# A change to a kernel

A Trainium2 kernel in raw Bass. Each change is traced through the code before it is run; then its result is given, and at the end why.

## The inputs

From the reference program:

~~~python
D_MODEL = 1024
BATCH = 1
SEQ = 512
DEPTH = 2
DEC_BATCH = 8
DEC_SEQ = 4
PAST_LEN = 1024
PAGE_SIZE = 128
N_A_LAYERS = DEPTH // 2
N_B_LAYERS = DEPTH - N_A_LAYERS
CHUNK = 128
A_WIDTH = 3 * D_MODEL // 4
A_GROUPS = 4
A_GROUP_DIM = A_WIDTH // A_GROUPS
MEM_TOKENS = 256
MEM_HEADS = 4
MEM_HEAD_DIM = 64
MEM_WIDTH = MEM_HEADS * MEM_HEAD_DIM
HEAD_DIM = 64
NSA_HEADS = A_WIDTH // HEAD_DIM
NSA_KV_HEADS = 4
GQA_GROUP = NSA_HEADS // NSA_KV_HEADS
NSA_WIDTH = NSA_HEADS * HEAD_DIM
KV_WIDTH = NSA_KV_HEADS * HEAD_DIM
N_BRANCH = 3
CMP_BLOCK = 32
CMP_STRIDE = 16
CMP_RATIO = CMP_BLOCK // CMP_STRIDE
CMP_HIDDEN = 2 * HEAD_DIM
SEL_BLOCK = 64
SEL_TOPK = 16
WINDOW = 512
SEL_Q_BLOCK = 32
ROPE_THETA = 500000.0
ROPE_DIM = HEAD_DIM // 4
D_FF = 4 * D_MODEL
DEEPNORM_ALPHA = (2.0 * DEPTH) ** 0.25
DEEPNORM_BETA = (8.0 * DEPTH) ** -0.25
LN_EPS = 1e-5
NEG = -1e30
FORCE_BONUS = 1e4
kernel_name = "yoco_gmlp_nsa_memory_decoder_step"
~~~

The reference program's inputs, by name, type and shape:

~~~text
x_prompt: float32 [1, 512, 1024]
x_sample: float32 [8, 4, 1024]
cache_cmp_kv: float32 [80, 128, 2, 4, 64]
cache_slc_kv: float32 [80, 128, 2, 4, 64]
cache_win_kv: float32 [8, 512, 2, 4, 64]
cache_mem_kv: float32 [2, 8, 256, 2, 4, 64]
page_table: int32 [8, 8]
mem_prompt: float32 [1, 256, 1024]
w_in_a: float32 [1, 1024, 1792]
ln_v_g: float32 [1, 768]
ln_v_b: float32 [1, 768]
w_spatial: float32 [1, 4, 128, 128]
b_spatial: float32 [1, 4, 128]
w_out_a: float32 [1, 1024, 1024]
w_in_b: float32 [1, 1024, 1060]
w_out_b: float32 [1, 1024, 1024]
w_kv_shared: float32 [1024, 1536]
cmp_pe: float32 [32, 2, 64]
w_phi1: float32 [32, 2, 64, 128]
w_phi2: float32 [2, 128, 64]
w_mem_kv: float32 [2, 1024, 512]
ln1_g: float32 [2, 1024]
ln1_b: float32 [2, 1024]
ln2_g: float32 [2, 1024]
ln2_b: float32 [2, 1024]
w_up: float32 [2, 1024, 4096]
w_down: float32 [2, 4096, 1024]
~~~

## The kernel

This version passes the check below. Parts that the changes do not touch are left out, as marked.

~~~python
from contextlib import ExitStack
import numpy as np
import concourse.bass as bass
from concourse import mybir
F32 = mybir.dt.float32
F32R = mybir.dt.float32r
I32 = mybir.dt.int32
ACT = mybir.ActivationFunctionType
ALU = mybir.AluOpType
AX = mybir.AxisListType.X
P = 128
D = 1024
# ... lines 13 to 21 left out
HD = 64
NH, NG, GQ = 12, 4, 3
FF = 4096
MEM = 256
PAST, PAGE = 1024, 128
STRIDE = 16
NSTR = PAST // STRIDE
# ... lines 29 to 33 left out
SCALE = HD ** -0.5
NEG = -1e30
QROWS = NG * GQ * DEC
C_ID, C_ONE, C_CAUS, C_CMP, C_VAL = 0, 128, 256, 768, 896
# ... lines 38 to 40 left out
SLOT = 2048
# ... lines 42 to 107 left out
def build(nc, w, o, scratch):
    with ExitStack() as ctx:
# ... lines 110 to 118 left out
        def sem(name):
            return ctx.enter_context(nc.semaphore(name))
        ps = ctx.enter_context(nc.psum_tensor("ps", [P, 8, 512], F32))
# ... lines 122 to 140 left out
        lnp = sb("lnp", [P, 76])
        kc_s = sb("kc_s", [P, NB, 2, NSTR])
        vc_s = sb("vc_s", [NSTR, NB, NG * HD])
        pe_bias = sb("pe_bias", [P, 2])
# ... lines 145 to 159 left out
        xc_hi = sb("xc_hi", [P, 2 * 8 * 512], F32R, at=addr["arena"])
        xc_lo = sb("xc_lo", [P, 2 * 8 * 512], F32R, at=addr["arena"] + 4 * 8192)
        phi_hi = sb("phi_hi", [P, 2 * SLOT], F32R, at=addr["resid"])
        phi_lo = sb("phi_lo", [P, 2 * SLOT], F32R, at=addr["sum1"])
        phi_raw = sb("phi_raw", [P, 2 * SLOT], F32, at=addr["w_raw"])
        small_rows = sb("small_rows", [P, 2 * NB * QROWS], F32, at=addr["q_bd"])
# ... lines 166 to 171 left out
        ident = cst[:, C_ID:C_ID + P]
        ones = cst[:, C_ONE:C_ONE + P]
        def region(t, at, *shape, parts=P):
            n = int(np.prod(shape))
            v = t[0:parts, at:at + n]
            names = "abcd"[:len(shape)]
            if len(shape) == 1:
                return v
            return v.rearrange(f"p ({' '.join(names)}) -> p {' '.join(names)}",
                               **{x: s for x, s in zip(names[:-1], shape[:-1])})
        stage_end = sem("stage_end")
        consts_in = sem("consts_in")
# ... lines 184 to 197 left out
        def meet(eng, stage):
            eng.drain().then_inc(stage_end, 1)
            eng.wait_ge(stage_end, 4 * (stage + 1))
# ... lines 201 to 229 left out
        def split_lo(dve, s1, par, n):
            dve.wait_ge(hi_ready, s1)
            nc.vector.tensor_tensor(w_lo[:, par, 0:n], w_raw[:, par, 0:n], w_hi[:, par, 0:n].bitcast(F32),
                                    ALU.subtract).then_inc(split_ready, 1)
        def act_split(act, s):
            if s < N_SLOTS:
                split_hi(act, s % 2, loaded(s), tiles_through(s - 2) if s >= 2 else None, slot_n(s))
# ... lines 237 to 309 left out
        def act_square(act, src, par, ready, ready_at, ln, step, cols=slice(0, TOK)):
# ... lines 311 to 313 left out
        def pool_sums(pool, src, par, ready, ready_at, ln, step, cols=slice(0, TOK)):
# ... lines 315 to 325 left out
        def pe_ln_first(pe):
            for b, v, done in ((4, sum1, sum1_done), (6, sum2, sum2_done)):
                pe.wait_ge(done, sums_at(0) + KA)
# ... lines 329 to 331 left out
        def pe_ln_half(pe, j, half):
            steps = LN_STEPS[j + 1] - (0 if half else TAIL[j])
            for b, v, done in ((4, sum1, sum1_done), (6, sum2, sum2_done)):
                pe.wait_ge(done, sums_at(j + 1) + steps)
# ... lines 336 to 342 left out
        def act_std(act, n, cols):
            act.wait_ge(var_ready, n)
            nc.scalar.activation(tmp[:, 0, cols], tmp[:, 0, cols], ACT.Sqrt, bias=cst[:, C_EPS:C_EPS + 1]).then_inc(std_ready, 1)
        def dve_var(dve, n, used, n_feat, cols, banks):
# ... lines 347 to 350 left out
            nc.vector.scalar_tensor_tensor(out=tmp[:, 0, cols].rearrange("p (h t) -> p h t", t=HALF), in0=ps[:, banks, 0:HALF],
                                           scalar=1.0 / n_feat, in1=tmp[:, 1, cols].rearrange("p (h t) -> p h t", t=HALF),
                                           op0=ALU.mult, op1=ALU.subtract).then_inc(var_ready, 1)
# ... lines 354 to 430 left out
        def act_norm(act, j, half, m):
            cols = cols_of(half)
            act.wait_ge(scaled, KA + half_no(j, half) + m + 1)
            nc.scalar.activation(x_tile(x_hi, m)[:, cols] if j < 3 else resid[:, m, cols], resid[:, m, cols], ACT.Identity,
                                 bias=lnp[:, 16 * j + 8 + m:16 * j + 9 + m]).then_inc(ln_hi, 1)
        def act_tail(act, j):
# ... lines 437 to 443 left out
            if nxt is not None:
                act_split(act, nxt)
# ... lines 446 to 450 left out
            if nxt is not None:
                act_split(act, nxt + 1)
# ... lines 453 to 459 left out
            if j < 3:
                for m in range(KD):
                    act.wait_ge(ln_lo, half_no(j, 1) + m + 1)
                    r = resid[:, m, cols_of(1)]
                    nc.scalar.activation(r, r, ACT.Identity, bias=lnp[:, 16 * j + 8 + m:16 * j + 9 + m]).then_inc(ln_whole, 1)
        def pool_tail(pool, j):
# ... lines 466 to 468 left out
            for half in range(2):
                pool.wait_ge(mean_ready, stat_no(j, half))
                for m in range(KD):
                    r = resid[:, m, cols_of(half)]
                    nc.gpsimd.tensor_tensor(r, r, mean[:, cols_of(half)], ALU.subtract).then_inc(centred, 1)
# ... lines 474 to 476 left out
            if j < 3:
                for m in range(KD):
                    pool.wait_ge(ln_lo, half_no(j, 0) + m + 1)
                    r = resid[:, m, cols_of(0)]
                    nc.gpsimd.tensor_scalar(r, r, lnp[:, 16 * j + 8 + m:16 * j + 9 + m], None, ALU.add).then_inc(ln_whole, 1)
        def dve_norm(dve, j, half, between=None):
            cols = cols_of(half)
            for m in range(KD + 2):
                if m == 4 and between is not None:
                    between()
                if m < KD:
                    r = resid[:, m, cols]
                    dve.wait_ge(centred, KA + half_no(j, half) + m + 1)
                    nc.vector.scalar_tensor_tensor(out=r, in0=r, scalar=lnp[:, 16 * j + m:16 * j + m + 1],
                                                   in1=rstd[:, cols], op0=ALU.mult, op1=ALU.mult).then_inc(scaled, 1)
                if m >= 2 and j < 3:
                    n = m - 2
                    dve.wait_ge(ln_hi, half_no(j, half) + n + 1)
                    nc.vector.scalar_tensor_tensor(out=x_tile(x_lo, n)[:, cols], in0=resid[:, n, cols],
                                                   scalar=lnp[:, 16 * j + 8 + n:16 * j + 9 + n],
                                                   in1=x_tile(x_hi, n)[:, cols].bitcast(F32), op0=ALU.add,
                                                   op1=ALU.subtract).then_inc(ln_lo, 1)
# ... lines 499 to 521 left out
        def each(eng, count, body, last_apart, first_apart=False):
            if first_apart:
                body(0, True, False)
            with eng.Fori(int(first_apart), count - 1 if last_apart else count) as i:
# ... lines 526 to 616 left out
        def dve_mlp(dve, l):
            for h in range(2):
                s0, t0, q0 = MLP_W[l] + 16 * h, MLP_T[l] + 24 * h, 32 * l + 16 * h
                def up(i, first, last):
                    for e in range(2):
                        if not (first and e == 0):
                            split_lo(dve, s0 + e + 2 + 2 * i, (s0 + e + 1) % 2, SLOT)
                        for n in range(2):
# ... lines 625 to 628 left out
                            nc.vector.tensor_tensor(h_lo[:, j, :], sq[:, n:n + 1, :], h_hi[:, j, :].bitcast(F32),
                                                    ALU.subtract).then_inc(h_lo_ready, 1)
# ... lines 631 to 692 left out
        small_in = sem("small_in")
        pages_in = sem("pages_in")
        phi1_in = sem("phi1_in")
        phi1_b_in = sem("phi1_b_in")
        cmp_in = [sem("cmp_in_even"), sem("cmp_in_odd")]
        rows_ready = sem("rows_ready")
        turned = sem("turned")
        turned_act = sem("turned_act")
        turned_dve = sem("turned_dve")
        params_turned = sem("params_turned")
        params_read = sem("params_read")
        hidden = sem("hidden")
        gelued = sem("gelued")
        blocks = sem("blocks")
        blocks_read = sem("blocks_read")
        phi_hi_ready = sem("phi_hi_ready")
# ... lines 709 to 714 stand in the diff
        def phi_tiles(t):
            return t[:, :].rearrange("p (l c n) -> p l c n", c=2, n=P)
        def xc_group(t, c, s):
            at = 4096 * c + 512 * s
            return t[:, at:at + 512]
        def load_phi1(eng, dst, done):
            for e in range(2):
# ... lines 722 to 733 stand in the diff
                    src = w["cmp_pe"].rearrange("(l e) c d -> e c l d", e=2)[e, c]
                    sp.dma_start(pe_rows[16 * c:16 * c + 16, HD * e:HD * e + HD], src).then_inc(small_in, 16)
            row = 0
            for l in range(2):
                for name in ("ln1_g", "ln1_b", "ln2_g", "ln2_b"):
                    sp.dma_start(ln_rows[row:row + 8, :], w[name][l].rearrange("(k p) -> k p", p=P)).then_inc(small_in, 16)
                    row += 8
            for name in ("ln_v_g", "ln_v_b"):
                sp.dma_start(ln_rows[row:row + KA, :], w[name][0].rearrange("(k p) -> k p", p=P)).then_inc(small_in, 16)
# ... lines 743 to 751 stand in the diff
                sp.dma_start(pages_s[:, b:b + 1], bass.AP(pt.tensor, pt.offset + 8 * b, [[1, 8], [0, 16], [1, 1]])
                             ).then_inc(pages_in, 16)
        N_SMALL = 16 * (8 + 2 + 4 + 2)
        PHI1_ONCE = 16 * 4
        cmp_rows_dram = w["cache_cmp_kv"].rearrange("n (a s) c h d -> (n a) (s c h d)", s=STRIDE)
        def pool_stage0(pool):
            pool.wait_ge(rows_ready, 1)
# ... lines 759 to 768 stand in the diff
                                             bass.IndirectOffsetOnAxis(rows_c[:, q:q + 1], 0)).then_inc(cmp_in[q % 2], 16)
        def turn_read(n):
            if n < 64:
                return turned_dve, n + 1
            return (turned_dve, 64 + (n - 64) // 2 + 1) if n % 2 == 0 else (turned_act, 64 + (n - 64) // 2 + 1)
        def pe_turn_group(pe, raw, n, n_str, first_wait):
            c, s = n // 8 % 2, n % 8
            at = raw[0:n_str, 0:STRIDE * ROW].rearrange("p (s e x) -> p s e x", s=8, e=2)
            if n - 4 >= first_wait:
# ... lines 778 to 784 stand in the diff
            c, s = n // 8 % 2, n % 8
# ... lines 786 to 794 stand in the diff
                    act.wait_ge(hidden, n // 8 - 1)
                act.wait_ge(turned, n + 1)
                for src, hi, _ in turn_views(n):
                    ins = nc.scalar.activation(hi, src, ACT.Copy)
                ins.then_inc(turned_act, 1)
        def dve_turn_lo(dve, n0, n1):
            for n in range(n0, n1):
                if n % 8 == 0 and n >= 16:
                    dve.wait_ge(hidden, n // 8 - 1)
                dve.wait_ge(turned_act, n + 1)
                for src, hi, lo in turn_views(n):
                    ins = nc.vector.tensor_tensor(lo, src, hi.bitcast(F32), ALU.subtract)
                ins.then_inc(turned_dve, 1)
        def pe_hidden_split(pe, q, c, between):
            if q:
                pe.wait_ge(gelued, 2 * (q - 1) + c + 1)
# ... lines 811 to 820 stand in the diff
                between(s)
        def act_gelu_split(act, q, c):
            act.wait_ge(hidden, 2 * q + c + 1)
# ... lines 824 to 832 stand in the diff
                for s in range(8):
                    n = 64 + 8 * c + s
                    if n % 2 != (who == "act"):
                        continue
                    eng.wait_ge(turned, n + 1)
                    for e in range(2):
                        for hp in range(2):
                            src = ps[HD * hp:HD * hp + HD, 2 + n % 4, 64 * e:64 * (e + 1)].rearrange("p (g n) -> p g n", g=2)
                            to = dst[HD * e:HD * e + HD, c, s, :].rearrange("p (g h n) -> p g h n", g=2, h=2)[:, :, hp, :]
                            ins = nc.scalar.activation(to, src, ACT.Copy) if who == "act" else nc.vector.tensor_copy(to, src)
                    ins.then_inc(turned_act if who == "act" else turned_dve, 1)
        def pe_compress_hidden(pe, q, src, wts, n0, n_seq, n_str):
            for c in range(2):
# ... lines 846 to 848 left out
                cols = NG * n_seq * n_str
                out = ps[:, 6 + c, 0:cols]
                out1 = out.rearrange("p (a n) -> p a n", n=n_str)[:, :, 0:n_str - 1]
# ... lines 852 to 854 left out
                for s in range(8):
                    nxt = src[:, c, s, :].rearrange("p (a n) -> p a n", n=n_str)[:, :, 1:n_str]
# ... lines 857 to 859 left out
        def act_compress_gelu(act, q, dst, cols, cs=(0, 1)):
            for c in cs:
# ... lines 862 to 864 left out
                nc.scalar.activation(dst[:, c, 0:cols], ps[:, 6 + c, 0:cols], ACT.Gelu_apprx_tanh,
                                     bias=pe_bias[:, c:c + 1]).then_inc(gelued, 1)
        def pe_compress_out(pe, q, src, n_seq, n_str):
            pe.wait_ge(gelued, 2 * q + 2)
            if q:
                pe.wait_ge(blocks_read, q)
            per = n_seq * n_str
            for h in range(NG):
                e, pr = h % 2, h // 2
                nc.tensor.matmul(ps[HD * e:HD * e + HD, 0, pr * per:(pr + 1) * per], phi2[:, 0, :],
                                 src[:, 0, h * per:(h + 1) * per], start=True, stop=True)
            for b in range(n_seq):
                for h in range(NG):
                    at = h * per + b * n_str
                    mm = nc.tensor.matmul(ps[0:n_str, 1, (b * NG + h) * HD:(b * NG + h + 1) * HD],
# ... lines 880 to 958 stand in the diff
                                            ALU.mult, ALU.add).then_inc(rows_ready, 1)
                    dve_split(dve, 0)
                    dve_split(dve, 1)
                if q:
                    dve.wait_ge(blocks, q)
                    b = 2 * (q - 1)
                    nc.vector.tensor_copy(kc_s[:, b:b + 2, :, :].rearrange("p b g n -> p g b n"),
                                          ps[:, 0, 0:256].rearrange("p (g b n) -> p g b n", g=2, b=2))
                    nc.vector.tensor_copy(vc_s[:, b:b + 2, :],
                                          ps[0:NSTR, 1, :].rearrange("p (b x) -> p b x", b=2)).then_inc(blocks_read, 1)
            meet(dve, 0)
        rows_in = sem("rows_in")
        x_turned = sem("x_turned")
        x_read = sem("x_read")
        x_hi_ready = sem("x_hi_ready")
        mem_hi_ready = sem("mem_hi_ready")
        operands_ready = sem("operands_ready")
        x_rows = region(xalt, 0, 5, D)
        m_rows = region(xalt, 5 * D, 2, D)
        m_hi, m_lo = h_lo[:, 0:4, :].rearrange("p a t -> p (a t)"), h_lo[:, 4:8, :].rearrange("p a t -> p (a t)")
        m_hi, m_lo = [x[:, 0:2048].rearrange("p (k m) -> p k m", m=MEM) for x in (m_hi, m_lo)]
        mkv = region(arena, 13184, 2, 2, 512)
        def pool_stage1(pool):
            pool.wait_ge(turned, 48)
# ... lines 983 to 987 left out
        def pe_stage1(pe):
            pe.wait_ge(rows_in, 48)
            for n in range(14):
                if n >= 4:
                    pe.wait_ge(x_read, n - 3)
                for k in range(4):
# ... lines 994 to 1000 left out
                    mm = nc.tensor.transpose(ps[:, 4 + n % 4, k * m:(k + 1) * m], src, ident[0:m, 0:m])
# ... lines 1002 to 1007 left out
        def act_stage1(act):
# ... lines 1009 to 1013 left out
            for s in range(W_MEM, W_MEM + 4):
                if s:
                    act_split(act, s + 1)
# ... lines 1017 to 1028 left out
        def dve_stage1(dve):
            for n in range(14):
# ... lines 1031 to 1037 left out
                else:
                    dve.wait_ge(mem_hi_ready, n - 9)
                    cols = slice((n - 10) // 2 * P, ((n - 10) // 2 + 1) * P)
                    ins = nc.vector.tensor_tensor(m_lo[:, k:k + 4, cols], bank.rearrange("p (k m) -> p k m", k=4),
                                                  m_hi[:, k:k + 4, cols].bitcast(F32), ALU.subtract)
# ... lines 1043 to 1046 left out
            for s in range(W_MEM, W_MEM + 5):
                if s >= 2:
                    dve_split(dve, s)
                if s in (W_MEM + 2, W_MEM + 3):
                    k = s - W_MEM - 2
                    dve.wait_ge(x_hi_ready, k + 1)
                    nc.vector.tensor_tensor(x3(x_lo)[:, 4 * k:4 * k + 4, :], resid[:, 4 * k:4 * k + 4, :],
                                            x3(x_hi)[:, 4 * k:4 * k + 4, :].bitcast(F32), ALU.subtract)
# ... lines 1055 to 1058 left out
        ATT_SIGNALS = ("scored", "max_ready", "exp_done", "weight", "normed", "turned", "pt_act", "pt_dve", "summed", "hi", "lo")
# ... lines 1060 to 1064 left out
        def att_totals(att):
            n, events = len(att["items"]), events_before(att, len(att["items"]))
            owners = [event_reader(att, ev)[0] for ev in range(events)]
            return {**{k: n for k in ("scored", "max_ready", "exp_done", "weight", "normed")}, "turned": events,
                    "pt_act": owners.count("act"), "pt_dve": owners.count("dve"), "summed": len(att["jobs"]),
                    "hi": len(att["outs"]), "lo": len(att["outs"])}
# ... lines 1071 to 1077 left out
        def wait_copied(eng, att, sm, ev):
            who, v = event_reader(att, ev)
            eng.wait_ge(*after(sm, "pt_act" if who == "act" else "pt_dve", v))
        def pt_place(att, job, parts=P):
# ... lines 1082 to 1084 left out
        def pe_att(pe, att, sm):
            items, jobs = att["items"], att["jobs"]
            done = 0
            for n in range(len(items) + SUM_LAG):
# ... lines 1089 to 1110 left out
                if 0 <= v < len(items):
                    u, ev = items[v], events_before(att, v)
                    pe.wait_ge(*after(sm, "normed", v + 1))
                    if u["block"]:
                        for i in range(NQT):
                            if ev + i >= 2:
                                wait_copied(pe, att, sm, ev + i - 2)
                            for r in range(GQ):
                                at = 32 * (GQ * i + r)
                                mm = nc.tensor.transpose(ps[0:32, 6 + (ev + i) % 2, r * P:(r + 1) * P],
                                                         att["pc"][:, at:at + 32], ident)
                            mm.then_inc(sm["turned"], 1)
                    else:
                        if ev >= 2:
                            wait_copied(pe, att, sm, ev - 2)
                        for c in range(0, u["n"], P):
                            mm = nc.tensor.transpose(ps[:, 6 + ev % 2, c:c + P], att["p"][:, v % 5, c:c + P], ident)
                        mm.then_inc(sm["turned"], 1)
                while done < len(jobs) and jobs[done]["due"] == n - SUM_LAG:
                    j = jobs[done]
                    out = ps[HD * j["e"]:HD * j["e"] + HD, j["out"] % 2, 0:P * j["tiles"]]
                    if j["first"] and j["out"] >= 2:
                        pe.wait_ge(*after(sm, "lo", j["out"] - 1))
# ... lines 1134 to 1136 left out
                    else:
                        for t in range(j["tiles"]):
                            wait_copied(pe, att, sm, events_before(att, j["due"] - t))
                        pt = pt_place(att, done)
# ... lines 1141 to 1145 left out
                    done += 1
        def att_copy(eng, who, att, sm, v):
            u, ev = att["items"][v], events_before(att, v)
            for i in range(NQT if u["block"] else 1):
                if event_reader(att, ev + i)[0] != who:
                    continue
                eng.wait_ge(*after(sm, "turned", ev + i + 1))
                bank = ps[:, 6 + (ev + i) % 2, :]
                if u["block"]:
                    if u["free_at"]:
                        eng.wait_ge(*after(sm, "summed", u["free_at"] + 3 * i))
                    dst, src = att["ptc"][:, i, :], bank[0:32, 0:GQ * P]
                else:
                    if u["free_at"]:
                        eng.wait_ge(*after(sm, "summed", u["free_at"]))
# ... lines 1161 to 1166 left out
        def act_att(act, att, sm, before):
            items, outs, done = att["items"], att["outs"], 0
            for n in range(len(items) + SUM_LAG + 1):
# ... lines 1170 to 1173 left out
                if n < len(items):
# ... lines 1175 to 1178 left out
                    else:
                        if n >= 5:
                            act.wait_ge(*after(sm, "turned", events_before(att, n - 4)))
                        nc.scalar.activation(att["p"][:, n % 5, 0:u["n"]], ps[:, 2 + n % 4, 0:u["n"]], ACT.Exp,
                                             bias=stat[:, 4 + r:5 + r], scale=SCALE if u["mask"] is None else -1.0,
                                             accum_out=stat[:, 8 + r:9 + r]).then_inc(sm["exp_done"], 1)
                while done < len(outs) and outs[done]["due"] == n - SUM_LAG - 1:
                    x = outs[done]
                    act.wait_ge(*after(sm, "summed", x["jobs"]))
                    src = ps[HD * x["e"]:HD * x["e"] + HD, done % 2, 0:x["cols"]]
                    nc.scalar.activation(x["hi"], src.rearrange("p (a t) -> p a t", a=x["hi"].shape[1]),
                                         ACT.Copy).then_inc(sm["hi"], 1)
                    done += 1
        def dve_att(dve, att, sm, before):
# ... lines 1193 to 1195 left out
            items, outs, done = att["items"], att["outs"], 0
            for n in range(len(items) + SUM_LAG + 2):
# ... lines 1198 to 1217 left out
                if n < len(items):
# ... lines 1219 to 1222 left out
                    if u["block"]:
                        pc3 = att["pc"].rearrange("p (a n) -> p a n", n=32)
                        if u["turned"]:
                            dve.wait_ge(*after(sm, "turned", u["turned"]))
# ... lines 1227 to 1233 left out
                        nc.vector.tensor_tensor(pc3, pc3, strided(att["pc_st"][:, 0:1], (1, 12), (0, 32)),
                                                ALU.subtract).then_inc(sm["max_ready"], 1)
                    elif u["mask"] is None:
# ... lines 1237 to 1247 left out
                while done < len(outs) and outs[done]["due"] == n - SUM_LAG - 2:
                    x = outs[done]
                    dve.wait_ge(*after(sm, "hi", done + 1))
                    src = ps[HD * x["e"]:HD * x["e"] + HD, done % 2, 0:x["cols"]]
                    nc.vector.tensor_tensor(x["lo"], src.rearrange("p (a t) -> p a t", a=x["hi"].shape[1]),
                                            x["hi"].bitcast(F32), ALU.subtract).then_inc(sm["lo"], 1)
                    done += 1
        def pool_att(pool, att, sm):
            for n, u in enumerate(att["items"]):
# ... lines 1257 to 1261 left out
                else:
                    pr = att["p"][:, n % 5, 0:u["n"]]
                    one = stat[:, 12 + n % 4:13 + n % 4]
                    if u["gate"] is None:
                        ins = nc.gpsimd.tensor_scalar(pr, pr, one, None, ALU.mult)
                    else:
                        ins = nc.gpsimd.tensor_scalar(pr, pr, one, u["gate"], ALU.mult, ALU.mult)
                    ins.then_inc(sm["normed"], 1)
        def no_prep(eng, n):
# ... lines 1271 to 1273 left out
        def dve_samples(dve, k0, times):
            dve.wait_ge(samples_hi, times)
            nc.vector.tensor_tensor(x3(x_lo)[:, k0:KD, SEQ:TOK], o_s[:, k0:KD, :],
                                    x3(x_hi)[:, k0:KD, SEQ:TOK].bitcast(F32), ALU.subtract)
        def mem_sems(name):
            return {k: sem(f"{name}_{k}") for k in
                    ("k_in0", "k_in1", "v_in", "q_ready", "turned", "kt_ready", "scored", "max_ready", "exp_done", "normed",
                     "p_turned", "pt_ready", "summed", "merged")}
        def pool_mem_key(pool, l, M, sm, b):
            kv = w["cache_mem_kv"][l].rearrange("b (p s) c h d -> b p s (c h d)", s=2)
            if b >= 2:
                pool.wait_ge(sm["turned"], M["past"]["turned"] + b - 1)
# ... lines 1286 to 1296 left out
        def pe_mem(pe, M, sm):
# ... lines 1298 to 1305 left out
            for b in range(NB):
# ... lines 1307 to 1309 left out
                for tt in range(2):
                    for s in range(2):
                        mm = nc.tensor.transpose(ps[:, 4 + b % 2, (2 * tt + s) * P:(2 * tt + s + 1) * P],
                                                 M["k"][:, b % 2, s, tt * P:(tt + 1) * P], ident)
                mm.then_inc(sm["turned"], 1)
# ... lines 1315 to 1318 left out
            for s in range(2):
                mm = nc.tensor.transpose(ps[:, 6, s * P:(s + 1) * P], M["p"][:, s * P:(s + 1) * P], ident)
# ... lines 1321 to 1330 left out
            for x in range(2 * NB):
                mm = nc.tensor.transpose(ps[:, 7, 8 * x:8 * x + 8], M["sums"][:, x * P:(x + 1) * P], ident[0:8, 0:8])
            mm.then_inc(sm["p_turned"], 1)
        def act_mem(act, M, sm):
            for b in range(NB):
                act.wait_ge(sm["turned"], M["past"]["turned"] + b + 1)
# ... lines 1337 to 1428 left out
        def pool_stage2(pool):
# ... lines 1430 to 1445 left out
            for m in range(KA):
                nc.gpsimd.tensor_tensor(v_t[:, m, :], v_t[:, m, :], mean[:, :], ALU.subtract).then_inc(centred, 1)
# ... lines 1448 to 1457 left out
        def pe_stage2(pe):
# ... lines 1459 to 1502 left out
            pe.wait_ge(ua["lo"], 4)
            pe_mem(pe, MA, mem_a)
            meet(pe, 2)
        def act_stage2(act):
            for s in range(W_INA, W_INA + 7):
                act_split(act, s + 1)
                for n in range(2):
# ... lines 1510 to 1513 left out
                    nc.scalar.activation(halves(dst), pair(t), ACT.Gelu_apprx_tanh if x < 2 * KA else ACT.Copy).then_inc(read_act, 1)
# ... lines 1515 to 1518 left out
            for m in range(KA):
                act.wait_ge(scaled, m + 1)
                nc.scalar.activation(v_t[:, m, :], v_t[:, m, :], ACT.Identity,
                                     bias=lnp[:, 70 + m:71 + m]).then_inc(v_normed, 1)
# ... lines 1523 to 1773 left out
        def dve_stage3(dve):
# ... lines 1775 to 1787 left out
            for g in range(NG):
                e, pr = g % 2, g // 2
# ... lines 1790 to 1793 left out
        def pool_stage3(pool):
            nc.gpsimd.memset(q_bd[:, :, :, :], 0.0).then_inc(q_bd_clear, 1)
            names = ("cmp", "slc", "win")
            for c in range(6):
# ... lines 1798 to 1803 left out
                done = kv_out[c] if c < 2 else outputs
                pool.dma_start(o[names[br] + "_p"].rearrange("(j p) v x -> v p j x", p=P)[kv], src[:, 0:4, :]).then_inc(done, 16)
                if br < 2:
                    dst = o[names[br] + "_s"][:, kv, :]
                    pool.dma_start(dst, src[0:SAMP, NQT, :]).then_inc(done, 16)
# ... lines 1809 to 1832 left out
        for name, parts, dims in (("pc", QROWS, (NB, 64)), ("pct", 64, (NB, QROWS)), ("pgt", 64, (NB, QROWS)),
                                  ("imp", QROWS, (NB, 14)), ("eq", QROWS, (NB, 14)), ("bias", QROWS, (NB, 16)), ("bx", QROWS, (P,)),
                                  ("snew", QROWS, (2, NB, DEC)), ("mx", QROWS, (NB, 2, 3)), ("st", QROWS, (4, NB))):
# ... lines 1836 to 1839 left out
        c_turned, c_copied, c_gated, c_imp, c_imp_read, c_imp2, c_done = (
            sem(f"c_{x}") for x in ("turned", "copied", "gated", "imp", "imp_read", "imp2", "done"))
        slc_in = [sem("slc_in_0"), sem("slc_in_1"), sem("slc_in_2")]
        s_turned, s_read_a, s_read_d, s_scored, s_max, s_exp, s_normed, s_summed, s_moved, s_sum_turned, s_out = (
            sem(f"s_{x}") for x in ("turned", "read_act", "read_dve", "scored", "max", "exp", "normed",
# ... lines 1845 to 1862 left out
        def nsa_att(items, jobs, outs):
            tile_jobs = len(jobs)
            for g in range(NG):
                e, pr = g % 2, g // 2
# ... lines 1867 to 1906 left out
        def q_part(g):
            e, pr = g % 2, g // 2
            return q_t[HD * e:HD * e + HD, GQ * pr:GQ * pr + GQ, 0:SEQ]
        def k_part(g):
            e, pr = g % 2, g // 2
# ... lines 1912 to 1931 left out
        def dve_prep(dve, n):
# ... lines 1933 to 1949 left out
            nc.vector.tensor_tensor(ks[g % 2][own(g), :, 1, :], k_part(g), ks[g % 2][own(g), :, 0, :].bitcast(F32),
                                    ALU.subtract).then_inc(k_lo_ready, 1)
            dve.wait_ge(q_hi_ready, g + 1)
            nc.vector.tensor_tensor(qs[g % 2][other(g), :, :], q_part(g), qs[g % 2][own(g), :, :].bitcast(F32),
                                    ALU.subtract).then_inc(q_lo_ready, 1)
# ... lines 1955 to 1959 left out
        def pool_stage4(pool):
# ... lines 1961 to 1969 left out
            pool.wait_ge(turned, 80)
# ... lines 1971 to 1983 left out
        def pe_stage4(pe):
# ... lines 1985 to 1988 left out
            pe.wait_ge(phi1_b_in, PHI1_ONCE)
# ... lines 1990 to 2027 left out
            def turn_keys(b):
# ... lines 2029 to 2031 left out
                for x in range(6):
                    n = s_group(b, x)
                    bank_wait(n)
                    for s in range(4):
                        src = slc[b % 3][:, 4 * (x % 2) + s, :] if x < 4 else win[b % 3][:, s, :]
                        pr = x // 2 if x < 4 else x - 4
# ... lines 2038 to 2109 left out
        def s_copy(eng, who, b, xs):
            for x in xs:
# ... lines 2112 to 2116 left out
                eng.wait_ge(s_turned, n + 1)
# ... lines 2118 to 2130 left out
        def act_stage4(act):
# ... lines 2132 to 2143 left out
            for b in range(NB):
# ... lines 2145 to 2147 left out
                nc.scalar.activation(small["snew"][:, 1, b, :], small["snew"][:, 1, b, :], ACT.Exp,
                                     bias=nm[:, 1:2], scale=SCALE, accum_out=sm[:, 3:4]).then_inc(s_exp, 1)
# ... lines 2150 to 2154 left out
                nc.scalar.activation(small["snew"][:, 0, b, :], small["snew"][:, 0, b, :], ACT.Exp,
                                     bias=nm[:, 0:1], scale=SCALE, accum_out=sm[:, 2:3]).then_inc(s_exp, 1)
# ... lines 2157 to 2170 left out
        def dve_stage4(dve):
# ... lines 2172 to 2186 left out
            nc.vector.tensor_tensor(live, sc, bcast(st[:, 0, :], NCS), ALU.subtract).then_inc(c_centred, 1)
# ... lines 2188 to 2217 left out
            nc.vector.tensor_scalar(small["bias"][:, :, 1:15], eq, NEG, None, ALU.mult).then_inc(c_done, 1)
# ... lines 2219 to 2258 left out
            for g in range(NG):
                e, pr = g % 2, g // 2
# ... lines 2261 to 2402 left out
~~~

## The check

Each version is built for the chip and then run in the instruction-level simulator with its race detector on. The run must end, and the outputs must be finite and agree with the reference within bounds. A version can fail by a data race, a semaphore race, a deadlock, NaN or inf, wrong values, a read of memory that it has not written, or a refusal by the build. The simulator fills memory that was never written with NaN and refuses most reads of bytes that still belong to an earlier tile. The race detector takes semaphore waits and drains, with what follows from them, as order. Queue order serves between TensorE's matmuls and transposes, except in the row-tile case below; on another engine it does not order a compute instruction's write after an earlier compute instruction's read, whatever the distance. It also counts as data races, when nothing orders them, two engines on one PSUM bank and 32-partition quadrant, reads included; two matmuls from different row tiles of one tiling mode into one bank and quadrant; and two Pool instructions in which different Q7 cores both read or both write the same 16 partitions, the cores being counted from each operand's start partition. A wait on an engine's compute instruction covers its earlier compute instructions. Most reads of SBUF or PSUM bytes last written under another tensor's name are refused, padding included.

## Change 1, to the kernel above

~~~diff
--- before.py
+++ after.py
@@ -709,6 +709,8 @@
         phi_ready = [sem("phi_ready_keys"), sem("phi_ready_values")]
         cmp_raw = [xalt, walt]
         gel = region(arena, 16384, 2, 512)
+        pe_row = region(small_rows, 3 * P, P, parts=1)
+        phi1_values_in = sem("phi1_values_in")
         pe_rows = region(small_rows, 0, P, parts=32)
         ln_rows = region(small_rows, P, P, parts=76)
         pe_cols = region(small_rows, 2 * P, 32)
@@ -722,12 +724,17 @@
                 src = w["w_phi1"].rearrange("(l e) c d n -> e d l c n", e=2)[e]
                 for c in range(2):
                     eng.dma_start(dst[HD * e:HD * e + HD, :, c, :], src[:, :, c, :]).then_inc(done, 16)
+        def load_phi(eng, c, done):
+            for e in range(2):
+                src = w["w_phi1"].rearrange("(l e) c d n -> e d l c n", e=2)[e]
+                eng.dma_start(phi_tiles(phi_raw)[HD * e:HD * e + HD, :, c, :], src[:, :, c, :]).then_inc(done, 16)
         def sp_stage0(sp):
             pt = w["page_table"]
             for q in range(4):
                 sp.dma_start(pages_c[:, q:q + 1], bass.AP(pt.tensor, pt.offset + 16 * q, [[1, 16], [0, 8], [1, 1]])
                              ).then_inc(pages_in, 16)
             sp.dma_start(cst[:, C_K8:NCONST], w["consts"][:, C_K8:NCONST]).then_inc(pages_in, 16)
+            sp.wait_ge(rows_ready, 1)
             sp.dma_start(cst[:, 0:C_K8], w["consts"][:, 0:C_K8]).then_inc(consts_in, 16)
             for c in range(2):
                 for e in range(2):
@@ -743,9 +750,11 @@
                 row += KA
             for c in range(2):
                 sp.dma_start(phi2[:, c, :], w["w_phi2"][c]).then_inc(small_in, 16)
+            sp.wait_ge(cmp_in[0], 16)
+            load_phi(sp, 1, phi1_values_in)
             for c in range(2):
                 sp.wait_ge(phi_ready[c], 1)
-            sp.wait_ge(params_turned, 2)
+            sp.wait_ge(params_turned, 4)
         def sp_pages(sp):
             pt = w["page_table"]
             for b in range(NB):
@@ -759,10 +768,6 @@
             for q in range(4):
                 if q == 1:
                     pool.wait_ge(cmp_in[0], 16)
-                if q == 2:
-                    pool.wait_ge(phi_hi_ready, 2)
-                    lo, raw, hi = (phi_tiles(t)[:, :, 1, :] for t in (phi_lo, phi_raw, phi_hi))
-                    nc.gpsimd.tensor_tensor(lo, raw, hi.bitcast(F32), ALU.subtract).then_inc(phi_ready[1], 1)
                 if q >= 2:
                     pool.wait_ge(turned, 16 * (q - 1))
                 nc.gpsimd.indirect_dma_start(cmp_raw[q % 2][:, 0:STRIDE * ROW], None, cmp_rows_dram,
@@ -778,7 +783,10 @@
                 pe.wait_ge(*turn_read(n - 4))
             for e in range(2):
                 for pr in range(2):
-                    mm = nc.tensor.transpose(ps[:, 2 + n % 4, (2 * e + pr) * n_str:(2 * e + pr + 1) * n_str],
+                    out = ps[:, 2 + n % 4, (2 * e + pr) * n_str:(2 * e + pr + 1) * n_str]
+                    if n < 64:
+                        out = out.rearrange("p (n b) -> p b n", b=2)
+                    mm = nc.tensor.transpose(out,
                                              at[:, s, e, (2 * c + pr) * P:(2 * c + pr + 1) * P], ident[0:n_str, 0:n_str])
             mm.then_inc(turned, 1)
         def turn_views(n):
@@ -786,9 +794,9 @@
             for e in range(2):
                 for hp in range(2):
                     src = ps[HD * hp:HD * hp + HD, 2 + n % 4, 2 * P * e:2 * P * (e + 1)]
-                    hi, lo = (xc_group(t, c, s)[HD * e:HD * e + HD, :].rearrange("p (n g h b) -> p h g b n", g=2, h=2, b=2)[:, hp]
+                    hi, lo = (xc_group(t, c, s)[HD * e:HD * e + HD, :].rearrange("p (g h x) -> p g h x", g=2, h=2)[:, :, hp, :]
                               for t in (xc_hi, xc_lo))
-                    yield src.rearrange("p (g b n) -> p g b n", g=2, b=2), hi, lo
+                    yield src.rearrange("p (g x) -> p g x", g=2), hi, lo
         def act_turn_hi(act, n0, n1):
             for n in range(n0, n1):
                 if n % 8 == 0 and n >= 16:
@@ -811,10 +819,12 @@
             for s in range(8):
                 pe.wait_ge(turned_dve, 16 * q + 8 * c + s + 1)
                 for j in range(2):
-                    hi, lo = xc_group(xc_hi, c, s)[:, 8 * j:512], xc_group(xc_lo, c, s)[:, 8 * j:512]
+                    out, hi, lo = (x.rearrange("p (h y) -> p h y", h=NG) for x in
+                                   (ps[:, 6 + c, :], xc_group(xc_hi, c, s), xc_group(xc_lo, c, s)))
+                    out, hi, lo = out[:, :, 0:P - 2 * j], hi[:, :, 2 * j:P], lo[:, :, 2 * j:P]
                     w1, w2 = (phi_tiles(t)[:, 8 * j + s, c, :] for t in (phi_hi, phi_lo))
                     for x, (lhsT, rhs) in enumerate(split_terms(w1, w2, hi, lo)):
-                        mm = nc.tensor.matmul(ps[:, 6 + c, 0:512 - 8 * j], lhsT, rhs, start=j == 0 and s == 0 and x == 0,
+                        mm = nc.tensor.matmul(out, lhsT, rhs, start=j == 0 and s == 0 and x == 0,
                                               stop=j == 1 and s == 7 and x == 2, skip_group_check=True)
                 if s == 7:
                     mm.then_inc(hidden, 1)
@@ -824,9 +834,9 @@
             if q:
                 act.wait_ge(blocks, q)
             else:
-                act.wait_ge(params_read, 2)
-            nc.scalar.activation(gel[:, c, :].rearrange("p (a n) -> p a n", n=NSTR),
-                                 ps[:, 6 + c, :].rearrange("p (n a) -> p a n", n=NSTR), ACT.Gelu_apprx_tanh,
+                act.wait_ge(params_read, 3 + 2 * c)
+            nc.scalar.activation(gel[:, c, :].rearrange("p (h b n) -> p h b n", h=NG, b=2),
+                                 ps[:, 6 + c, :].rearrange("p (h n b) -> p h b n", h=NG, b=2), ACT.Gelu_apprx_tanh,
                                  bias=pe_bias[:, c:c + 1]).then_inc(gelued, 1)
         def compress_copy(eng, who, dst):
             for c in range(2):
@@ -880,79 +890,93 @@
                                           src[:, 1, at:at + n_str], phi2[:, 1, :], start=True, stop=True)
             mm.then_inc(blocks, 1)
         def pe_stage0(pe):
-            def params():
-                pe.wait_ge(small_in, N_SMALL)
-                nc.tensor.transpose(ps[:, 7, 0:76], ln_rows[:, :], ident[0:76, 0:76])
-                nc.tensor.transpose(ps[:, 7, 128:160], pe_rows[:, :], ident[0:32, 0:32]).then_inc(params_turned, 1)
-                pe.wait_ge(params_read, 1)
-                pe.wait_ge(phi1_in, PHI1_ONCE)
-                for c in range(2):
-                    for l in range(16):
-                        mm = nc.tensor.matmul(ps[:, 7, 256 + c:257 + c], phi_tiles(phi_raw)[:, l, c, :],
-                                              pe_cols[:, 16 * c + l:16 * c + l + 1], start=l == 0, stop=l == 15)
+            def bias(c):
+                for l in range(16):
+                    mm = nc.tensor.matmul(ps[0:1, 1, 0:P], pe_cols[:, 16 * c + l:16 * c + l + 1], phi_tiles(phi_raw)[:, l, c, :],
+                                          start=l == 0, stop=l == 15)
                 mm.then_inc(params_turned, 1)
-            pe.wait_ge(consts_in, 16)
+            def bias_column(c):
+                pe.wait_ge(params_read, 2 + 2 * c)
+                nc.tensor.transpose(ps[:, 1, 256:257], pe_row, ident[0:1, 0:1]).then_inc(params_turned, 1)
             def turn(n):
                 if n < 64:
                     q = n // 16
                     if n % 16 == 0:
                         pe.wait_ge(cmp_in[q % 2], 16 * (q // 2 + 1))
                     pe_turn_group(pe, cmp_raw[q % 2], n, P, 0)
-            for n in range(8):
+            pe.wait_ge(consts_in, 16)
+            pe.wait_ge(small_in, N_SMALL)
+            nc.tensor.transpose(ps[:, 1, 0:76], ln_rows[:, :], ident[0:76, 0:76])
+            nc.tensor.transpose(ps[:, 1, 128:160], pe_rows[:, :], ident[0:32, 0:32]).then_inc(params_turned, 1)
+            for n in range(4):
                 turn(n)
-            params()
             for q in range(4):
                 for c in range(2):
+                    def between(s):
+                        if q == 0 and s == 3:
+                            pe.wait_ge(params_read, 1 + 2 * c)
+                            bias(c)
+                        if q == 0 and s == 5:
+                            bias_column(c)
+                        if c == 0 and q >= 1 and s == 2:
+                            pe_compress_out(pe, q - 1, gel, 2, NSTR)
+                        turn(16 * q + 8 * c + s + 4)
                     if q == 0:
                         pe.wait_ge(phi_ready[c], 1)
-                        pe.wait_ge(params_read, 2)
-                    pe_hidden_split(pe, q, c, lambda s: turn(16 * q + 8 * c + 8 + s))
-                    if c == 1 and q < 3:
-                        pe_compress_out(pe, q, gel, 2, NSTR)
+                    pe_hidden_split(pe, q, c, between)
             pe_compress_out(pe, 3, gel, 2, NSTR)
             meet(pe, 0)
         def act_stage0(act):
-            load_phi1(act, phi_tiles(phi_raw), phi1_in)
             def phi(c):
-                act.wait_ge(phi1_in, PHI1_ONCE)
+                act.wait_ge(phi1_values_in if c else phi1_in, 32)
                 nc.scalar.activation(phi_tiles(phi_hi)[:, :, c, :], phi_tiles(phi_raw)[:, :, c, :], ACT.Copy).then_inc(phi_hi_ready, 1)
-            act_turn_hi(act, 0, 4)
+            act.wait_ge(rows_ready, 1)
+            load_phi(act, 0, phi1_in)
+            act_turn_hi(act, 0, 1)
             phi(0)
-            act_turn_hi(act, 4, 8)
+            act_turn_hi(act, 1, 6)
             phi(1)
-            act_turn_hi(act, 8, 16)
+            act_turn_hi(act, 6, 12)
             for q in range(4):
-                for c in range(2):
-                    if q == 3 and c == 0:
-                        act.wait_ge(turned, 64)
-                        act_split(act, 0)
-                        act_split(act, 1)
-                    act_gelu_split(act, q, c)
-                    if q < 3:
-                        act_turn_hi(act, 16 * (q + 1) + 8 * c, 16 * (q + 1) + 8 * c + 8)
+                act_gelu_split(act, q, 0)
+                act_turn_hi(act, 16 * q + 12, min(16 * q + 20, 64))
+                if q == 3:
+                    act.wait_ge(turned, 64)
+                    act_split(act, 0)
+                    act_split(act, 1)
+                act_gelu_split(act, q, 1)
+                act_turn_hi(act, 16 * q + 20, min(16 * q + 28, 64))
             meet(act, 0)
         def dve_stage0(dve):
-            def params():
-                dve.wait_ge(small_in, N_SMALL)
-                dve.wait_ge(params_turned, 1)
-                nc.vector.tensor_copy(lnp[:, :], ps[:, 7, 0:76])
-                nc.vector.tensor_copy(pe_cols[:, :], ps[:, 7, 128:160]).then_inc(params_read, 1)
-                dve.wait_ge(phi_hi_ready, 1)
-                lo, raw, hi = (phi_tiles(t)[:, :, 0, :] for t in (phi_lo, phi_raw, phi_hi))
-                nc.vector.tensor_tensor(lo, raw, hi.bitcast(F32), ALU.subtract).then_inc(phi_ready[0], 1)
-                dve.wait_ge(params_turned, 2)
-                nc.vector.tensor_copy(pe_bias[:, :], ps[:, 7, 256:258]).then_inc(params_read, 1)
+            def phi(c):
+                dve.wait_ge(phi_hi_ready, c + 1)
+                lo, raw, hi = (phi_tiles(t)[:, :, c, :] for t in (phi_lo, phi_raw, phi_hi))
+                nc.vector.tensor_tensor(lo, raw, hi.bitcast(F32), ALU.subtract).then_inc(phi_ready[c], 1)
+            def bias(c):
+                dve.wait_ge(params_turned, 2 + 2 * c)
+                nc.vector.tensor_copy(pe_row[:, :], ps[0:1, 1, 0:P]).then_inc(params_read, 1)
+                dve.wait_ge(params_turned, 3 + 2 * c)
+                nc.vector.tensor_copy(pe_bias[:, c:c + 1], ps[:, 1, 256:257]).then_inc(params_read, 1)
             dve.wait_ge(pages_in, 16 * 5)
             nc.vector.tensor_scalar(rows_c[:, :], pages_c[:, :], float(PAGE // STRIDE), cst[:, C_K8:C_K8 + 1],
                                     ALU.mult, ALU.add).then_inc(rows_ready, 1)
             dve.wait_ge(consts_in, 16)
-            for q in range(5):
-                if q == 0:
-                    dve_turn_lo(dve, 0, 8)
-                    params()
-                    dve_turn_lo(dve, 8, 16)
-                elif q < 4:
-                    dve_turn_lo(dve, 16 * q, 16 * q + 16)
+            dve.wait_ge(small_in, N_SMALL)
+            dve.wait_ge(params_turned, 1)
+            nc.vector.tensor_copy(lnp[:, :], ps[:, 1, 0:76])
+            nc.vector.tensor_copy(pe_cols[:, :], ps[:, 1, 128:160]).then_inc(params_read, 1)
+            dve_turn_lo(dve, 0, 1)
+            phi(0)
+            dve_turn_lo(dve, 1, 6)
+            phi(1)
+            dve_turn_lo(dve, 6, 8)
+            bias(0)
+            dve_turn_lo(dve, 8, 15)
+            bias(1)
+            dve_turn_lo(dve, 15, 24)
+            for q in range(1, 5):
+                if q < 4:
+                    dve_turn_lo(dve, 16 * q + 8, min(16 * q + 24, 64))
                 if q == 4:
                     dve.wait_ge(pages_in, 16 * (5 + NB))
                     nc.vector.tensor_scalar(rows_s[:, :], pages_s[:, :], float(PAGE // 8), cst[:, C_K16:C_K16 + 1],
~~~

### Trace

1. The diff, hunk by hunk.
- New names `pe_row` (`small_rows`, columns 384..511, one partition) and `phi1_values_in`.
- New `load_phi`. SP waits `rows_ready` 1 before the constants, later waits `cmp_in[0]` 16, loads the values half of `phi_raw`, and ends on `params_turned` 4.
- Pool loses the `phi_lo` values subtraction and its `phi_hi_ready` wait.
- Transposes with n < 64 write with step 2 in PSUM banks 2..5; `turn_views` reads plainly and stores head-major.
- The hidden matmuls take per-head 3-D operands in bank 6+c.
- The gelu wait becomes `params_read` 3+2c, with a new view order.
- PE, ACT and DVE stage 0 are rescheduled: four turns up front, bias through bank 1, `pe_compress_out` moved into a callback, new DVE and ACT ranges.

2. Space and the writers of `pe_row`. QROWS = 4·3·4 = 48 and NB is 8 (the batch), so `small_rows` holds 2·8·48 = 768 columns; 384..511 fits and misses `pe_cols` at 256..287. DVE writes `pe_row` and PE reads it after `params_read` 2+2c. The second write waits `params_turned` 4, which is after transpose 3 read the first row. Closed by those waits.

3. Could the SP wait on `cmp_in[0]` be met by different increments? Pool's q=2 gather needs `turned` 16. Turn 15 is issued at q=0, c=1, s=3, after `phi_ready[1]`, which needs `phi1_values_in`, whose DMAs SP issues after its wait. Ordered, so only the q=0 gather meets 16.

4. SP startup. DVE's `rows_ready` needs `pages_in` 80: four page DMAs plus one constants DMA, all issued ahead of the new SP wait. No cycle.

5. Layout. Transposed columns are strings (b, n); the output view "p (n b) -> p b n" stores (n, b) within each 128 columns. The stored group is (g, h, n, b), so each head has 128 columns. For j=1, `hi[:, :, 2:128]` adds the next stride for both sequences into `out[:, :, 0:126]`. The gelu view turns (h n b) into (h b n), which `pe_compress_out` reads as `h * per + b * n_str`. Values agree. fp32 outputs of 504 columns stay in one 2 KiB bank.

6. Bias values. `lhsT` is `pe_cols[:, k:k+1]`, `rhs` is [128,128], output [1,128]; the one-partition transpose gives [128,1]. Counts: `params_turned` runs 1, 2, 3, 4, 5 and `params_read` 1, 2, 3, 4, 5. `bias(c)` waits 1+2c, the column 2+2c, gelu 3+2c. Raw weights are covered through `phi_ready[c]`, following `phi_hi_ready` and the load waits of 32 (two DMAs). Bank 1 alternates under these waits, and the first `pe_compress_out` waits `gelued` 2, behind `params_read` 5. No bank conflict here.

7. Does q=0 progress? PE turns 0..3, then turn s+4 after slice s. ACT performs hi 0, phi(0), hi 1..5, phi(1), hi 6..11; DVE follows with lo 0, phi(0), lo 1..5, phi(1), lo 6..7, bias(0). Turn 7 is issued at s=3, before the column wait at s=5, so DVE reaches `params_read` 2. At c=1, `bias(1)` at s=3 needs only 3; DVE's lo 8..14 needs turn 14, issued at s=2. Then DVE copies row and column around PE's s=5. q=0 completes.

8. q=1. DVE's `dve_turn_lo(dve, 15, 24)` needs turn 23, issued at q=1, c=0, s=3. At s=2 there PE runs `pe_compress_out(pe, 0, ...)`: `gelued` 2 comes from ACT after hi 12..19, whose turn 19 was issued at q=0, c=1, s=7. With q=0 as argument there is no `blocks_read` wait. `blocks` becomes 1. PE continues to c=1, s=7, issuing turn 16+8+7+4 = 35. ACT does hi 20..27, gelu(1,0), hi 28..35, gelu(1,1); `gelued` reaches 4.

9. When is `blocks_read` 1 given? In DVE's loop, q=1 first runs `dve_turn_lo(dve, 16 * q + 8, min(16 * q + 24, 64))`, i.e. 24..39, and only then `dve.wait_ge(blocks, q)` and the copies with `then_inc(blocks_read, 1)`. So `blocks_read` 1 lies behind lo 39, which waits `turned_act` 40, which waits `turned` 40.

10. PE at q=2, c=0. s=0 issues turn 36 and s=1 turn 37, making `turned` 38. Slice 2 waits `turned_dve` 35, met. Its callback then calls `pe_compress_out(pe, 1, gel, 2, NSTR)` before `turn(38)`. Inside, `gelued` 4 is met; then `if q: pe.wait_ge(blocks_read, q)` waits for 1. DVE has finished at most lo 37 and waits `turned_act` 39. ACT, in hi 36..43, waits `turned` 39 for n=38. Turn 38 stands behind PE's wait.

11. Could anything else release it? `blocks_read` is incremented only by that DVE copy in the stage 0 lines printed, and `turned` once per group by PE. PE executes its own stream in order, so turn 38 cannot pass the wait. The cycle PE → `blocks_read` 1 → DVE lo 38 → ACT hi 38 → PE turn 38 is closed. The old order gave DVE lo 16..31 before its q=1 copy; the new range extends it two groups past what PE has issued.

12. Remaining places. Removing Pool's subtraction is matched by DVE's `phi(1)`. SP's closing `params_turned` 4 covers the last raw read, `bias(1)`, before new weights enter `w_raw`. The q=3 splits follow `turned` 64 as before.

13. Weighing: operands, layout, bias counts and the `cmp_in` wait hold on the printed lines. The four-way dependence of step 10 does not depend on timing and is met in stage 0 before any output. The forecast is a hang at q=2, c=0, s=2.

Verdict before the run: it deadlocks (chance of passing: 3 in 100).

### Result

The version deadlocked.

~~~text
DeadlockException: Deadlock detected!
simulate(): machine quiescent with 58 timeline(s) still parked — deadlock:
  core 0 I-11952: parked on SemWait { wait: SyncWait { sync_type: semaphore, id: 137, ant_name: Some("turned"), wait_mode: sem_ge_imm, wait_value: Some(39), wait_reg: None }, receive_overhead_ns: 8 }
  core 0 I-136: parked on SemWait { wait: SyncWait { sync_type: semaphore, id: 105, ant_name: Some("split_ready"), wait_mode: sem_ge_imm, wait_value: Some(1), wait_reg: None }, receive_overhead_ns: 0 }
  core 0 I-14536: parked on SemWait { wait: SyncWait { sync_type: semaphore, id: 138, ant_name: Some("turned_act"), wait_mode: sem_ge_imm, wait_value: Some(39), wait_reg: None }, receive_overhead_ns: 7 }
[cut]
~~~

## Trying a fix

Steps 9 and 10 found it: ACT's `turned` 39 is hi 38, DVE's `turned_act` 39 is lo 38; PE's `blocks_read` 1 lies beyond the cut. Copy q must precede lo 16q+22; ending each range at 16q+16 does this and keeps PE's new order.

~~~diff
--- before.py
+++ after.py
@@ -974,8 +974,8 @@
             dve_turn_lo(dve, 8, 15)
             bias(1)
-            dve_turn_lo(dve, 15, 24)
+            dve_turn_lo(dve, 15, 16)
             for q in range(1, 5):
                 if q < 4:
-                    dve_turn_lo(dve, 16 * q + 8, min(16 * q + 24, 64))
+                    dve_turn_lo(dve, 16 * q, 16 * q + 16)
                 if q == 4:
                     dve.wait_ge(pages_in, 16 * (5 + NB))
~~~

The copy for q=1 now follows lo 31, whose turn PE issues at q=1, c=1, s=3, after `blocks` 1; q=2 and q=3 repeat this. PE therefore finds `blocks_read` on its way. The ranges still cover 0 to 63 once, so `turned_dve` counts stay right. A race in the strided transposes, bias path or left-out lines could have been hidden, since the run stopped early, but the printed waits hold. Chance of passing: 85 in 100.

The patched version passed the check.

The run confirms that both edited lines together remove the deadlock and that no race or wrong value lay behind it in the simulator; the patched version was not run on a chip. The patch cures the fault. It gives up DVE's lookahead: for q=1 and q=2, groups 16q+16 to 16q+23 now follow copy q, as before the change, though groups through 16q+21 could precede it. PE's and ACT's new schedules stay.

## Why change 1 failed

The deciding rule comes from the code: each engine meets its waits in program order, so a release must not stand behind work that its waiter issues only after the wait. Before the change, DVE ran no group past 31 before copy 1, and PE issued turns 32..39 in q=1, c=1 ahead of its call with q=1. A chip would hang too: the Trainium skill's page "Debugging Trainium Hangs" names unsatisfiable semaphore waits as a cause. The failing version was not run there.

The trace in hindsight. Steps 9 and 10 decided it. The turn numbers recount: 32+0+4 = 36 and 32+1+4 = 37 give `turned` 38.

The patched version keeps the layout, the bias chain, the `cmp_in` wait and the removed Pool subtraction, and it passes, which bears out steps 2 to 7 and 12 for the simulator. Step 8 also holds: the first call has q=0 and skips the `blocks_read` wait. Steps 11 and 12 lean on printed stage 0 lines only. PE's wait on `blocks_read` 1 is not in the printed part of the message; the printed code of `pe_compress_out` gives it, and the two parked waits and the passing patch agree with it.

To carry over. When a change moves a producer's issue order, its wait for a release, or the batch that a consumer runs before giving that release, compare the highest group the batch needs with the highest group the producer has issued when it reaches the wait for that release, at every trip where that wait is active.
